# A change to a kernel

A Trainium2 kernel in Tile. Each change is traced through the code before it is run; then its result is given, and at the end why.

## The inputs

From the reference program:

~~~python
D_MODEL = 1024
BATCH = 1
SEQ = 256
DEPTH = 2
GRID_W = 64
CTX_LEN = 256
NORM_EPS = 1e-6
ML_WIDTH = D_MODEL
ML_HEADS = 4
ML_HD = ML_WIDTH // ML_HEADS
ML_CHUNK = 64
ML_M_INIT = -1e30
LRU_WIDTH = D_MODEL
LRU_BLOCKS = 16
LRU_BD = LRU_WIDTH // LRU_BLOCKS
LRU_CONV = 4
LRU_C = 8.0
RW_WIDTH = D_MODEL
RW_HD = 64
RW_HEADS = RW_WIDTH // RW_HD
RW_DECAY_RANK = 64
RW_ICLR_RANK = 64
RW_GATE_RANK = 128
RW_DECAY_SCALE = math.exp(-0.5)
RW_LN_EPS = 64e-5
FFN_HIDDEN = -(-8 * D_MODEL // (3 * 256)) * 256
N_BRANCHES = 3
RW_SPLITS = (RW_WIDTH, RW_WIDTH, RW_WIDTH, 2 * RW_DECAY_RANK, 2 * RW_ICLR_RANK, RW_GATE_RANK)
RW_SEG = 3 * RW_WIDTH + 2 * RW_DECAY_RANK + 2 * RW_ICLR_RANK + RW_GATE_RANK
IN_NAMES = ('ml_q', 'ml_k', 'ml_v', 'ml_o', 'ml_i', 'ml_f', 'lru_x', 'lru_gate', 'rw', 'merge')
IN_SPLITS = (ML_WIDTH, ML_WIDTH, ML_WIDTH, ML_WIDTH, 2 * ML_HEADS, 2 * ML_HEADS, LRU_WIDTH, LRU_WIDTH, RW_SEG, N_BRANCHES * D_MODEL)
IN_WIDTH = sum(IN_SPLITS)
~~~

The reference program's inputs, by name, type and shape:

~~~text
x: float32 [1, 256, 1024]
c: float32 [1, 1024]
ctx: float32 [1, 256, 1024]
c_ctx: float32 [1024]
w_mod: float32 [2, 1024, 6144]
b_mod: float32 [2, 6144]
norm1_w: float32 [2, 1024]
norm2_w: float32 [2, 1024]
w_in: float32 [2, 1024, 12688]
ml_ig_b: float32 [2, 2, 4]
ml_fg_b: float32 [2, 2, 4]
ml_norm_w: float32 [2, 1024]
lru_conv_w: float32 [2, 4, 1024]
lru_conv_b: float32 [2, 1024]
lru_gr_w: float32 [2, 2, 16, 64, 64]
lru_gr_b: float32 [2, 2, 1024]
lru_gi_w: float32 [2, 2, 16, 64, 64]
lru_gi_b: float32 [2, 2, 1024]
lru_lambda: float32 [2, 2, 1024]
rw_mu: float32 [2, 3456]
rw_decay0: float32 [2, 2, 1024]
rw_decay_up: float32 [2, 2, 64, 1024]
rw_iclr0: float32 [2, 2, 1024]
rw_iclr_up: float32 [2, 2, 64, 1024]
rw_gate_up: float32 [2, 128, 1024]
rw_k_k: float32 [2, 1024]
rw_k_a: float32 [2, 1024]
rw_r_k: float32 [2, 1024]
rw_ln_w: float32 [2, 1024]
rw_ln_b: float32 [2, 1024]
out_ml: float32 [2, 1024, 1024]
out_lru: float32 [2, 1024, 1024]
out_rw: float32 [2, 1024, 1024]
w_out: float32 [2, 1024, 1024]
w_ffn_in: float32 [2, 1024, 5632]
w_ffn_out: float32 [2, 2816, 1024]
final_norm_w: float32 [1024]
~~~

## The kernel

This version passes the check below. Parts that the changes do not touch are left out, as marked.

~~~python
import math
from contextlib import ExitStack
import numpy as np
import concourse.bacc as bacc
import concourse.bass as bass
import concourse.tile as tile
from concourse import mybir
from concourse.bass_utils import run_bass_kernel_spmd
F32 = mybir.dt.float32
F32R = mybir.dt.float32r
AF = mybir.ActivationFunctionType
ALU = mybir.AluOpType
# ... lines 13 to 17 left out
KC = 8
S = 256
T = 512
# ... lines 21 to 25 left out
CH = 32
# ... lines 27 to 34 left out
SW = 60
THR = 3100
# ... lines 37 to 51 left out
MB = 1
LAT = 110
# ... lines 54 to 87 left out
def constants():
# ... lines 89 to 105 left out
    sm = np.ones((128, S), np.float32)
# ... lines 107 to 116 left out
def layout(inp):
# ... lines 118 to 123 left out
    vecs = np.zeros((L, 128, NVEC), np.float32)
# ... lines 125 to 132 left out
    for l in range(L):
# ... lines 134 to 162 left out
        for p in range(8):
# ... lines 164 to 169 left out
            for b, n in enumerate(("out_ml", "out_lru", "out_rw")):
                wb(f"mg{b}_{p}", w[:, mgo + 1024 * b + 128 * p:mgo + 1024 * b + 128 * p + 128])
                wb(f"out{b}_{p}", f[n][l][:, 128 * p:128 * p + 128])
# ... lines 173 to 187 left out
    o["cst"] = np.concatenate([c[n] for n, _ in CST], 1)
    return o
class KB:
    def __init__(self, tc, es, A):
        self.tc, self.nc, self.A, self.es = tc, tc.nc, A, es
        self.sd = "left"
        self.cst = self.pool("cst", 1)
        self.pw = self.pool("pw", 2)
        self.ps = self.pool("ps", 2, space=PSUM)
        self.dr = self.pool("dr", 2, space=DRAM)
        nc = self.nc
        c = self.cst.tile([128, NCST], F32, name="cst")
        nc.scalar.dma_start(out=c, in_=A["cst"])
        self.c = {n: c[:, o:o + k] for n, (o, k) in COFF.items()}
        self.ident = self.c["ident"]
        self.cost, self.cols, self.done = 0.0, 0.0, set()
        self.wx, self.nraw = None, 0
        self.now, self.free, self.locks = 0.0, {"V": 0.0, "S": 0.0}, set()
        self.one = self.cst.tile([128, 1], F32, name="one")
        nc.vector.memset(self.one, 1.0)
        self.mhalf = self.cst.tile([128, 1], F32, name="mhalf")
        nc.vector.memset(self.mhalf, -0.5)
    def pool(self, name, bufs, es=None, **kw):
        return (es or self.es).enter_context(self.tc.tile_pool(name=name, bufs=bufs, **{**({} if "space" in kw else {"reuse_waits": "tile"}), **kw}))
    def psum(self, tag, shape, bufs=None):
        return self.ps.tile(shape, F32, name=tag, tag=tag, bufs=bufs)
    def mm(self, n=T):
        return self.psum("mm", [128, n], 2)
    def sm(self, shape):
        return self.psum("sm", shape, 2)
    def two(self):
        return self.psum("u2", [128, 2, T], 1)
    def tr(self, out, x, ident, hd):
        if hd == 0:
            self.nc.tensor.transpose(out, x, ident)
        else:
            self.nc.tensor.matmul(out, x, ident, start=True, stop=True)
    def mmul(self, out, lhsT, rhs, start=True, stop=True, quads=False):
        self.nc.tensor.matmul(out, lhsT, rhs, start=start, stop=stop)
        m, n = 1, 1
        for v in lhsT.shape[1:]:
            m *= v
        for v in rhs.shape[1:]:
            n *= v
        if rhs.dtype == F32R:
            c = 0.42 * n + 3 if n >= 256 else 213
        elif m <= 32:
            c = 12 + 0.4 * n
        elif quads:
            c = 10 + 0.5 * n
        elif m <= 64:
            c = 26 + 0.9 * n
        else:
            c = 1.72 * n if n > 2 else 30
        self.cost += c
        self.cols += n * lhsT.shape[0] / 128
    def took(self, sw=SW):
        r = ("pe", self.cost + sw, self.cols)
        self.cost = self.cols = 0.0
        return r
    def op(self, e, cost, after=0.0):
        self.free[e] = max(self.free[e], self.now + LAT, after) + cost
        return self.free[e]
    def at(self, e, cost):
        return ("on", self.op(e, cost) - SL)
    def end(self, e, cost):
        return ("at", self.op(e, cost) + LAT)
    def weave(self, tasks, cols):
        live = [[g, 0.0, None, False] for g in tasks]
# ... lines 257 to 262 stand in the diff
        eng = mybir.EngineType
        with self.tc.manual_schedule(engines={eng.PE, eng.SP, eng.DVE, eng.Activation, eng.Pool}):
            i = None
            while live:
                if i is None:
# ... lines 268 to 274 stand in the diff
                        tick += TICK
                        slow, count = (1.0 if count > THR else 2.0), 0.0
                    while recent and recent[0][0] < self.now - TICK:
                        recent.pop(0)
                    light = [x for x in ready if x[3]]
                    if light:
                        i = light[0]
                    elif fill in ready:
                        if sum(c for _, c in recent) < cols + (HYS if burst else -HYS):
                            i = fill
                        burst = i is fill
                    i[3] = False
                    if i[2] and i[2][0] == "lock":
                        self.locks.add(i[2][1])
                    i[2] = None
# ... lines 290 to 300 stand in the diff
                        i = None
                    continue
                if k == "spawn":
                    live.insert(live.index(i) + 1, [v[0], 0.0, None, False])
                    continue
                if k == "aside":
                    live.insert(0, [v[0], 0.0, None, True])
                    continue
                if k == "wait":
                    i[1] = self.now + v[0]
# ... lines 311 to 314 left out
                elif k == "lock":
# ... lines 316 to 319 left out
    def split(self, hi, lo, x):
        n = x.shape[-1]
        for a in range(0, n, 512) if len(x.shape) == 2 else (None,):
            i = slice(None) if a is None else (slice(None), slice(a, min(a + 512, n)))
            self.nc.scalar.copy(hi[i], x[i])
            self.nc.vector.tensor_tensor(out=lo[i], in0=x[i], in1=hi[i].bitcast(F32), op=ALU.subtract)
    def rawtile(self):
        self.nraw += 1
        if self.wx is not None and self.nraw % (self.wxn + 2) >= 2:
# ... lines 329 to 338 left out
    def wpart(self, raw, i, n=512, pool=None):
        if pool is None:
            hi, lo = (self.pw.tile([128, 512], F32R, name=x, tag=x, bufs=3) for x in ("whi", "wlo"))
        else:
            hi, lo = (pool.tile([128, 512], F32R, name=x, bufs=4) for x in ("vhi", "vlo"))
        self.split(hi[:, 0:n], lo[:, 0:n], raw[:, 512 * i:512 * i + n])
        return [x.rearrange("p (k c) -> p k c", c=128) for x in (hi, lo)]
# ... lines 346 to 351 left out
    def gemm(self, ps, w, a, t0=0, n=T, start=True, stop=True, koff=0, nk=KC):
# ... lines 353 to 359 left out
    def gemm2(self, pss, blocks, a, t0=0, hooks=None, pool=None, mid=None, raws=None):
        raws = raws or [self.wraw(self.A["wA"][b]) for b in blocks]
        ws = {}
        def run(ns, ks, t0, t1, first, last, hooks):
            for k in ks:
                for n in ns:
# ... lines 366 to 368 left out
                    for i, (x, y) in enumerate(((0, 1), (0, 0), (1, 0))):
                        self.nc.tensor.matmul(pss[n][:, t0:t1], w[x][:, k % 4], a[y][:, k, t0:t1], start=first and k == ks[0] and i == 0, stop=last and k == ks[-1] and i == 2)
                if k in hooks:
                    hooks[k]()
        if mid is not None:
# ... lines 374 to 377 left out
        if hooks is None:
# ... lines 379 to 382 left out
        for n in range(2):
            if pool is None:
                del ws[n, 0]
            run((n,), range(4), S, T, False, True, {})
    def products(self, jobs, h):
# ... lines 388 to 390 left out
        def part(n, i, first=False):
            hi, lo = (self.pw.tile([128, 512], F32R, name=x, tag=x, bufs=3) for x in ("whi", "wlo"))
            x = raw[n][:, 512 * i:512 * i + 512]
            self.nc.scalar.copy(hi, x)
# ... lines 395 to 408 left out
        for n, (_, t0, take) in enumerate(jobs):
# ... lines 410 to 412 left out
            for k in range(KC):
                if k % 4 == 0:
                    yield ("until", ("w", w_id, 2 * n + k // 4))
                for i, (x, y) in enumerate(((0, 1), (0, 0), (1, 0))):
                    self.mmul(ps[:, t0:], w[2 * n + k // 4][x][:, k % 4], h[y][:, k, t0:], start=k == 0 and i == 0, stop=k == KC - 1 and i == 2)
                    yield self.took(0.0)
                if k % 4 == 0 and n + 1 < len(jobs):
                    yield ("aside", part(n + 1, k // 4))
                    if k == 4 and n + 2 < len(jobs):
                        raw.append(self.wraw(self.A["wA"][jobs[n + 2][0]]))
                if k == 3:
                    while self.stores:
                        self.stores.pop(0)()
            yield ("aside", evac(n, ps))
        yield ("until", ("evac", w_id, len(jobs) - 1))
        while self.stores:
            self.stores.pop(0)()
    def params(self, l):
        nc = self.nc
        v = self.cst.tile([128, NVEC], F32, name="vecs", tag="vecs", bufs=1)
# ... lines 433 to 441 left out
        self.hka, self.omka, self.hnw = d[:, 86:94], d[:, 94:102], d[:, 102:110]
        nc.vector.tensor_scalar(self.hka, self.vec("k_a"), 0.5, None, ALU.mult)
        nc.vector.tensor_scalar(self.omka, self.vec("k_a"), -0.5, 1.0, ALU.mult, ALU.add)
# ... lines 445 to 449 left out
    def vec(self, name, j=None):
        o, n = VOFF[name]
        if j is None:
            return self.v[:, o:o + n]
        return self.v[:, o + j:o + j + 1]
    def rw_pools(self, es):
        self.re = self.pool("re", 1, es, side=self.sd)
        self.rl = self.pool("rl", 1, es, side=self.sd)
    def shifted(self, ps, j, ns, out):
# ... lines 459 to 461 left out
        nc.scalar.activation(out=o3, in_=p3, func=AF.Identity, scale=self.omm[:, j:j + 1])
        yield self.at("S", 571)
        for a, b in ((slice(1, S), slice(0, S - 1)), (slice(0, S - 1), slice(1, S))):
            nc.vector.scalar_tensor_tensor(out=o3[:, :, a], in0=p3[:, :, b], scalar=self.hmu[:, j:j + 1], in1=o3[:, :, a], op0=ALU.mult, op1=ALU.add)
            yield self.at("V", 660)
    def tmp(self, shape, tag="tmp", bufs=1):
        return self.re.tile(shape, F32, name=tag, tag=tag, bufs=bufs)
    def stage(self, n=T):
        return self.pw.tile([128, T], F32, name="stage", tag="stage", bufs=SB)
    def low_gemm(self, l, h, hooks=None, mid=None, raws=None):
        ps = self.two()
        pss = [ps[:, 0], ps[:, 1]]
        self.gemm2(pss, [(l, BLK[n]) for n in ("dd", "ad")], h, hooks=hooks, mid=mid, raws=raws)
        return pss
    def rw_low(self, l, pss):
        nc = self.nc
        V, SC = nc.vector, nc.scalar
        re, rl = self.re, self.rl
        self.low = {}
        for i, n in enumerate(("dd", "ad")):
            x, xd = (re.tile([128, T], F32, name=t, tag=t) for t in (("kap", "th"), ("bp", "ah"))[i])
            yield from self.shifted(pss[i], 24 + i, 2, x)
            if n == "dd":
                SC.activation(out=x, in_=x, func=AF.Tanh)
# ... lines 486 to 490 left out
            for d, (a, b) in enumerate(((x, xd), (xd, x))):
                hi = re.tile([128, T], F32R, name="lowhi", tag="al")
                st = rl.tile([128, T], F32R, name=f"{n}{d}")
                SC.copy(st[0:64], a[0:64])
                yield self.at("S", 520)
                SC.copy(hi[64:128], b[64:128])
                yield self.at("S", 520)
                V.tensor_tensor(out=st[64:128], in0=b[64:128], in1=hi[64:128].bitcast(F32), op=ALU.subtract)
                yield self.at("V", 602)
                self.low[n].append(st)
        self.done.add(("low", l))
    def rw_gd(self, l, t0):
        def take(ps):
            x = self.stage()
            yield from self.shifted(ps[:, t0:], 26, (T - t0) // S, x[:, t0:])
            self.nc.scalar.activation(out=x[:, t0:], in_=x[:, t0:], func=AF.Tanh, scale=0.5)
# ... lines 507 to 513 stand in the diff
            self.done.add(("gd", l))
            return None
        return ((l, BLK["gd"]), t0, take)
    def rw_gate(self, l, t0):
        nc = self.nc
        self.gate = self.dr.tile([128, KC, T], F32, name="gate")
        yield ("until", ("gd", l))
# ... lines 521 to 529 stand in the diff
            nc.vector.tensor_tensor(out=lo, in0=x, in1=hi.bitcast(F32), op=ALU.subtract)
            yield self.end("V", 602)
        store = None
# ... lines 533 to 539 stand in the diff
                yield ("wait", GWT)
            y = self.rl.tile([128, T], F32, name="gy", tag="Y", bufs=2)
            nc.scalar.copy(y[:, t0:], gp[:, t0:])
            store = lambda p=p, y=y: nc.sync.dma_start(out=self.gate[:, p, t0:], in_=y[:, t0:])
            yield self.at("S", 478)
        store()
        self.done.add(("gate", l))
    def rw_proj(self, l, q, ctx_out):
        pd = self.pd[q] = self.dr.tile([128, 3, 2, T], F32, name="pd", bufs=4)
        def job(j, i, n, m, ts):
            def take(ps):
                x = self.stage()
                yield from self.shifted(ps[:, ts:], m, (T - ts) // S, x[:, ts:])
                def store():
                    self.nc.sync.dma_start(out=pd[:, i, j, ts:], in_=x[:, ts:])
                    if (j, i) == (1, 2):
                        self.done.add(("proj", l, q))
                return store
            return ((l, BLK[f"{n}{2 * q + j}"]), ts, take)
        for j in range(2):
            for i, n in enumerate("kvr"):
                yield job(j, i, n, (8, 16, 0)[i] + 2 * q + j, S if n == "r" and not ctx_out else 0)
    def rw_prep(self, l, u, ctx_out):
        nc = self.nc
        V, G, SC = nc.vector, nc.gpsimd, nc.scalar
        rl, re = self.rl, self.re
        q, s = u // 2, u % 2
        yo = bool(s or ctx_out)
        n = 64 if yo else 32
        ts = slice(S * s, S * s + S)
        yield ("until", ("low", l))
        yield ("until", ("load", l, u))
        if u > 2:
            yield ("until", ("chain", l, u - 3))
        k, r, v, w = self.loaded.pop(u)
        kap = re.tile([128, 2, S], F32, name="kap")
# ... lines 576 to 584 stand in the diff
            ah, al = (re.tile([128, 512], F32R, name=n) for n in ("ah", "al"))
            SC.copy(ah, x)
            yield self.at("S", 520)
            V.tensor_tensor(out=al, in0=x, in1=ah.bitcast(F32), op=ALU.subtract)
            yield self.end("V", 602)
            return ah, al
        def low(w, x, m):
            ps = self.sm([128, 2, S])
            for d in range(2):
                c = slice(256 * m + 128 * d, 256 * m + 128 * d + 128)
                self.mmul(ps[:, d], w[0][:, c], x[d][:, ts], True, False)
                self.mmul(ps[:, d], w[1][:, c], x[d][:, ts], False, True)
            return ps
        def wtanh(j, zw):
            p = 2 * q + j
            th = re.tile([128, 2, S], F32, name="th")
            for d in range(2):
                SC.activation(out=th[:, d], in_=zw[:, d], func=AF.Tanh, scale=0.5, bias=self.hdec[:, 8 * d + p:8 * d + p + 1])
                yield self.at("S", 358)
            return th
        def decay(j, th, za):
            p = 2 * q + j
            at = re.tile([128, 2, S], F32, name="at")
# ... lines 608 to 615 stand in the diff
            yield self.at("V", 335)
            pp = re.tile([128, 2, 8, 33], F32, name="pp")
            V.memset(pp[:, 0, :, 0:1], 1.0)
            V.memset(pp[:, 1, :, 32:33], 1.0)
            for d in range(2):
                SC.activation(out=pp[:, d, :, 1 - d:33 - d], in_=ct(th[:, d]), func=AF.Exp, scale=-0.5 * DSC)
                yield self.at("S", 307)
# ... lines 623 to 630 stand in the diff
            V.tensor_copy(PL[:, j, 1, ::-1], pp[:, 1, :, 0:1])
            yield self.at("V", 150)
            return th, at, pp, kt
        def rows(j, x):
            p = 2 * q + j
            ko, bo = 32 * j, 32 - 32 * j
            cs, at, pp, kt = x
            V.scalar_tensor_tensor(out=at, in0=at, scalar=1.0, in1=kap[:, j:j + 1].broadcast_to([128, 2, S]), op0=ALU.add, op1=ALU.mult)
            yield self.at("V", 602)
            bk = re.tile([128, 2, 8, 64], F32, name="bk", bufs=2)
            for d in range(2):
                f = (lambda x: x[:, ::-1, ::-1]) if d else (lambda x: x)
                V.tensor_tensor(out=f(bk[:, d, :, ko:ko + 32]), in0=ct(kt[:, d]), in1=ct(cs[:, d]), op=ALU.mult)
                yield self.at("V", 335)
                V.scalar_tensor_tensor(out=f(bk[:, d, :, bo:bo + 32]), in0=ct(at[:, d]), scalar=0.5, in1=ct(cs[:, d]), op0=ALU.mult, op1=ALU.mult)
                yield self.at("V", 335)
                V.tensor_tensor(out=f(kr[:, j, d, :, 0:32]), in0=ct(kap[:, j]), in1=pp[:, d, :, d:32 + d], op=ALU.mult)
                yield self.at("V", 335)
                if yo:
                    o = kr[:, j, d, :, 32:64]
                    V.tensor_tensor(out=o[:, ::-1] if d else o, in0=ct(r[:, j]), in1=pp[:, d, :, 1 - d:33 - d], op=ALU.mult)
                    yield self.at("V", 335)
            if yo:
                V.tensor_tensor(out=bp[:, j], in0=kt[:, 0], in1=kt[:, 1], op=ALU.add)
                yield self.at("V", 335)
                V.scalar_tensor_tensor(out=bp[:, j], in0=r[:, j], scalar=self.vec("r_k", p), in1=bp[:, j], op0=ALU.mult, op1=ALU.mult)
                yield self.at("V", 396)
            yield ("at", self.free["V"] + LAT)
# ... lines 659 to 664 stand in the diff
                        for hd in range(2):
                            R, o = slice(64 * hd, 64 * hd + 64), 64 * (hd ^ j)
                            self.mmul(pss[j][o:o + 64, c, 0:n], bks[j][R, d, c], kr[R, j, d, c, 0:n], quads=True)
                    yield self.took(0.0)
                mk = self.c["masks"][:, 64 * d:64 * d + n]
# ... lines 670 to 675 stand in the diff
                    b = 64 * x + 32 - 32 * j
                    nc.sync.dma_start(out=sc1[x, j].rearrange("q s t -> s q t"), in_=Am[b:b + 32, j, :, :, 0:32].rearrange("p d c t -> p (d c) t"))
        sq = self.tmp([128, 2, S])
        for j in range(2):
# ... lines 680 to 685 stand in the diff
        yield self.took()
        rn = re.tile([128, 8], F32, name="rn")
        V.tensor_scalar(rn, ss.rearrange("p a b -> p (a b)"), 1e-24, None, ALU.max)
        t = self.op("V", 80)
        G.tensor_tensor(out=rn, in0=rn, in1=self.mhalf.broadcast_to([128, 8]), op=ALU.pow)
        t = self.op("G", PW, t + LAT)
# ... lines 692 to 701 stand in the diff
        yield ("pe", 440, 512)
# ... lines 703 to 715 stand in the diff
                th = yield from wtanh(1, zw)
            x = yield from decay(j, th, za)
            if not j:
                w = self.rw_aux(l, 2 * q + 1)
            bk = yield from rows(j, x)
            bks.append(bk)
# ... lines 722 to 780 stand in the diff
        self.nc.sync.dma_start(out=x, in_=self.A["aux"][l, p])
        return x
    def rw_load(self, l, ctx_out):
        nc, re = self.nc, self.re
        for u in range(8):
            q, s = u // 2, u % 2
            yo = bool(s or ctx_out)
            ts = slice(S * s, S * s + S)
            yield ("until", ("proj", l, q))
            if u:
                yield ("until", ("rows", l, u - 1))
            yield ("wait", 2500)
            kr = re.tile([128, 2, 2, S], F32, name="kr0")
            v = re.tile([128, 2, S], F32, name="v0", bufs=2)
            nc.sync.dma_start(out=kr[:, 0], in_=self.pd[q][:, 0, :, ts])
            x = self.rw_aux(l, 2 * q)
            if yo:
                nc.sync.dma_start(out=kr[:, 1], in_=self.pd[q][:, 2, :, ts])
            nc.sync.dma_start(out=v, in_=self.pd[q][:, 1, :, ts])
            self.loaded[u] = (kr[:, 0], kr[:, 1], v, x)
            yield ("wait", 3500)
            self.done.add(("load", l, u))
    def rw_solve(self, l, u, Am, sc1):
        nc, G, re = self.nc, self.nc.gpsimd, self.re
        if u:
            yield ("until", ("solve", l, u - 1))
        yield ("wait", DMW)
        N = re.tile([64, 32, 32], F32, name="N")
        nc.sync.dma_start(out=N, in_=sc1.rearrange("x h q s t -> (x h q) s t"))
        yield ("wait", DML)
        et = re.tile([64, 256], F32, name="et")
        for i in range(1, 31):
            w = 31 - i
            tv = et[:, 0:i * w].rearrange("p (a b) -> p a b", b=w)
            G.tensor_tensor(out=tv, in0=N[:, 0:i, i:i + 1].broadcast_to([64, i, w]), in1=N[:, i:i + 1, i + 1:32].broadcast_to([64, i, w]), op=ALU.mult)
            yield ("on", self.op("G", 130 + 1.74 * i * w) - 1500)
            G.tensor_tensor(out=N[:, 0:i, i + 1:32], in0=N[:, 0:i, i + 1:32], in1=tv, op=ALU.subtract)
            yield ("on", self.op("G", 149 + 2.1 * i * w) - 1500)
        G.memset(N.rearrange("p s t -> p (s t)")[:, 0:1024:33], -1.0)
        yield ("on", self.op("G", 100) + LAT)
        sc2 = self.dr.tile([2, 2, 16, 32, 32], F32, name="sc2")
        nc.sync.dma_start(out=sc2.rearrange("x h q s t -> (x h q) s t"), in_=N)
        yield ("wait", DML)
        for hd in range(2):
            for j in range(2):
                b = 64 * hd + 32 - 32 * j
                nc.sync.dma_start(out=Am[b:b + 32, j, :, :, 0:32].rearrange("p d c t -> p (d c) t"), in_=sc2[hd, j].rearrange("q s t -> s q t"))
        self.ready[u] = self.now + DMR
        self.done.add(("solve", l, u))
    def rw_chain(self, l, n, ctx_out, emit):
        nc = self.nc
        V, G, SC = nc.vector, nc.gpsimd, nc.scalar
        rl, re = self.rl, self.re
        yield ("until", ("prep", l, n))
        yield ("until", ("solve", l, n))
        u = self.unit.pop(n)
        yo = bool(n % 2 or ctx_out)
        if yo and n > 1 and (ctx_out or n > 3):
            yield ("until", ("tail", l, n - 2 if ctx_out else n - 4))
        yield ("at", self.ready[n])
        q, s = n // 2, n % 2
        kr, Am, bkT, PL, UV = (u[x] for x in ("kr", "Am", "bkT", "PL", "UV"))
        Sp = self.state if s else None
        yo = bool(s or ctx_out)
        HJ = [(hd, j) for hd in range(2) for j in range(2)]
        R = [slice(64 * hd, 64 * hd + 64) for hd in range(2)]
        def X(hd, j):
            return R[hd ^ j]
        def U(hd, j):
            b = 64 * (hd ^ j) + 32 - 32 * j
            return slice(b, b + 32)
        def Q(hd, j):
            return slice(64 * hd + 32 * j, 64 * hd + 32 * j + 32)
        Y = rl.tile([128, 8, 64], F32, name="Y", bufs=2) if yo else None
        def tokens(i):
            x = self.psum("xy", [128, 2, 64], 1)
            one = i == 0 and Sp is None
            for d in range(2):
# ... lines 859 to 865 stand in the diff
        for i in range(8):
            last = s == 1 and i == 7
            y = None
            if Sp is not None:
                for d in range(2):
                    for hd, j in HJ:
                        self.mmul(x[U(hd, j), d], kr[R[hd], j, d, i, 0:32], Sp[R[hd], j, d], start=False, stop=d == 1)
                yield self.took()
            xs = rl.tile([128, 2, 64], F32, name="xs", bufs=2)
            V.tensor_copy(xs, x)
            t = self.op("V", 198)
            if not last and Sp is not None:
                sd = rl.tile([128, 2, 2, 64], F32, name="sd")
                V.tensor_tensor(out=sd, in0=Sp, in1=PL[:, :, :, i].broadcast_to([128, 2, 2, 64]), op=ALU.mult)
                self.op("V", 335)
            if yo:
                if "sc" in self.locks:
                    yield ("lock", "sc")
                self.locks.add("sc")
                y = self.psum("sc", [128, 2, 64], 1)
                if Sp is not None:
                    for d in range(2):
                        for hd, j in HJ:
                            self.mmul(y[Q(hd, j), d], kr[R[hd], j, d, i, 32:64], Sp[R[hd], j, d], start=d == 0, stop=False)
                    yield self.took(0.0)
            yield ("at", t + LAT + WAIT[0])
            u2 = self.two()
            us, sp = (u2[:, :, 128 * a:128 * a + 128].rearrange("p j (d v) -> p j d v", v=64) for a in range(2))
            for d in range(2):
                for hd, j in HJ:
                    self.mmul(us[U(hd, j), j, d], Am[U(hd, j), j, d, i, 0:32], xs[U(hd, j), d])
            yield self.took()
# ... lines 898 to 907 stand in the diff
                yield self.took(0.0)
            yield ("at", max(self.free[e] for e in "VS") + LAT + WAIT[1])
            Sn = None
            if not last:
# ... lines 912 to 918 stand in the diff
                    V.tensor_copy(Sn, sp)
                else:
                    V.tensor_tensor(out=Sn, in0=sp, in1=sd, op=ALU.add)
            snt = self.op("V", 335) + LAT + WAIT[2]
# ... lines 923 to 929 stand in the diff
                    V.tensor_copy(o, y)
                else:
                    V.tensor_tensor(out=o, in0=y, in1=o, op=ALU.add)
                self.op("V", 198)
                self.locks.discard("sc")
            yield ("at", snt)
            Sp = Sn
        self.state = Sp
        self.done.add(("chain", l, n))
        if yo:
            yield ("spawn", self.rw_tail(l, n, Y, u["bv"], emit))
    def rw_tail(self, l, u, Y, bv, emit):
        nc = self.nc
        V, G, SC = nc.vector, nc.gpsimd, nc.scalar
        re = self.rl
        q, s = u // 2, u % 2
        m = re.tile([128, 8], F32, name="m")
        V.tensor_reduce(m, Y, AX.X, ALU.add)
        V.tensor_scalar(m, m, -1.0 / 64, None, ALU.mult)
        yield self.at("V", 670)
        V.tensor_tensor(out=Y, in0=Y, in1=m[:, :, None].broadcast_to([128, 8, 64]), op=ALU.add)
        yield self.at("V", 602)
        sq = re.tile([128, 8, 64], F32, name="ysq", tag="ysq")
        SC.activation(out=sq, in_=Y, func=AF.Square)
        yield self.at("S", 520)
        vr = re.tile([128, 8], F32, name="var")
        V.tensor_reduce(vr, sq, AX.X, ALU.add)
        V.tensor_scalar(vr, vr, 1.0 / 64, 64e-5, ALU.mult, ALU.add)
        yield self.at("V", 670)
        G.tensor_tensor(out=vr, in0=vr, in1=self.mhalf.broadcast_to([128, 8]), op=ALU.pow)
        yield ("on", self.op("G", 1500))
        V.tensor_tensor(out=Y, in0=Y, in1=vr[:, :, None].broadcast_to([128, 8, 64]), op=ALU.mult)
        ts = slice(S * s, S * s + S)
        gt = re.tile([128, 2, S], F32, name="gt", tag="ysq")
# ... lines 964 to 966 left out
        yield ("lock", "sc")
        yt = self.psum("sc", [128, 2, S], 1)
        for c in range(8):
            for hd in range(2):
                R = slice(64 * hd, 64 * hd + 64)
                self.mmul(yt[R, :, 32 * c:32 * c + 32], Y[:, c], self.ident[:, R])
        yield self.took()
        for j in range(2):
            p = 2 * q + j
            V.scalar_tensor_tensor(out=bv[:, j], in0=yt[:, j], scalar=self.vec("ln_w", p), in1=bv[:, j], op0=ALU.mult, op1=ALU.add)
            yield self.at("V", 396)
        self.locks.discard("sc")
        for j in range(2):
            p = 2 * q + j
            V.scalar_tensor_tensor(out=gt[:, j], in0=bv[:, j], scalar=self.vec("ln_b", p), in1=gt[:, j], op0=ALU.add, op1=ALU.mult)
            yield self.at("V", 396)
        emit(q, s, gt)
        self.done.add(("tail", l, u))
# ... lines 985 to 992 left out
        return self.cst.tile([128, NMOD, 2], F32, name="modv", tag="modv", bufs=2)
    def mod(self, l, mv, b, rounds, half=None):
        nc = self.nc
        for r in rounds:
            ps = self.psum("xy", [128, 256], 1)
            for k in range(KC):
                w = self.rawtile()
                src = self.A["wM"][l, 128 * k:128 * k + 128]
                if half is None:
# ... lines 1002 to 1012 left out
            for i in range(2):
                nc.tensor.transpose(tp[:, i], ms[:, 128 * i:128 * i + 128], self.ident)
            for i in range(1 if half is None else 2):
                if half is None:
                    n, c = 4, slice(8 * r, 8 * r + 8)
                else:
                    n, c = 2, slice(8 * i + 4 * half, 8 * i + 4 * half + 4)
                nc.vector.tensor_tensor(
                    out=mv[:, c].rearrange("p (q b) c -> p q b c", b=2),
                    in0=tp.rearrange("p b (q x) -> p q b x", x=32)[:, n * i:n * i + n, :, 0:2],
                    in1=b[:, c].rearrange("p (q b) -> p q b", b=2)[:, :, :, None].broadcast_to([128, n, 2, 2]),
                    op=ALU.add)
            yield
    def norm_sum(self, x, k, t0, t1=T, pool=None, eng=None):
        if k == 0:
            self.nsq = pool.tile([128, T], F32, name="nsq", bufs=1)
        nsq = self.nsq[:, t0:t1]
        sq = self.stage()[:, t0:t1] if k else nsq
        self.nc.scalar.activation(out=sq, in_=x[:, k, t0:t1], func=AF.Square)
# ... lines 1032 to 1035 left out
        if k >= KC - 2:
            self.nc.tensor.matmul(self.nps[0:32, t0:t1], self.one.broadcast_to([128, 32]), nsq if k < KC - 1 else sq, start=k == KC - 2, stop=k == KC - 1)
    def norm_root(self, t0, t1=T):
        for _ in self.norm_steps(t0, t1):
            pass
    def norm_steps(self, t0, t1=T):
        nc = self.nc
        V, G = nc.vector, nc.gpsimd
# ... lines 1044 to 1052 left out
        G.tensor_tensor(out=r[:, b0:b1], in0=r[:, b0:b1], in1=self.mhalf.broadcast_to([128, b1 - b0]), op=ALU.pow)
# ... lines 1054 to 1057 left out
    def norm(self, x, t0, t1, new, scale, shift, hh, hl, perm=False, ks=range(KC)):
        nc = self.nc
        V, G, SC = nc.vector, nc.gpsimd, nc.scalar
        rb = self.nrb
        ss = range(t0 // S, t1 // S)
        for i, k in enumerate(ks):
            one = len(ss) == 1
# ... lines 1065 to 1089 left out
    def spill(self, t0, out, func=None, scale=1.0):
# ... lines 1091 to 1099 left out
    def spill_now(self, t0, out, func=None, scale=1.0):
# ... lines 1101 to 1109 left out
        V = nc.vector
# ... lines 1111 to 1117 left out
        V.tensor_tensor(out=z, in0=e, in1=den, op=ALU.mult)
        V.tensor_tensor(out=z2, in0=z, in1=z, op=ALU.mult)
# ... lines 1120 to 1123 left out
        V.tensor_tensor(out=acc, in0=acc, in1=z, op=ALU.mult)
        V.tensor_scalar(e, lam, -1.0, 0.0, ALU.mult, ALU.max)
        V.scalar_tensor_tensor(out=acc, in0=acc, scalar=2.0, in1=e, op0=ALU.mult, op1=ALU.add)
        V.tensor_scalar(self.spn, acc, -4.0, None, ALU.mult)
        V.tensor_scalar(self.spp, acc, 4.0, None, ALU.mult)
    def lru(self, l, g, src, ctx_out, yd):
        nc = self.nc
        V, G, SC = nc.vector, nc.gpsimd, nc.scalar
        l1 = self.l1
        t0 = 0 if ctx_out else S
        a = l1.tile([128, 2, 2, T], F32, name="la")
        th = l1.tile([128, 2, 2, T], F32, name="lth")
        iu = l1.tile([128, 2, 2, T], F32, name="liu")
        ge = l1.tile([128, 2, T], F32, name="lge")
        for jj in range(2):
# ... lines 1139 to 1158 left out
            for d in range(2):
                c = slice(8 * d + j, 8 * d + j + 1)
                z = []
                for w in range(2):
                    zp = self.sm([128, T])
                    for b in range(2):
                        R = slice(64 * b, 64 * b + 64)
                        nc.tensor.matmul(zp[R], lw[R, d, w], u[R], start=True, stop=True)
                    z.append(zp)
                R = l1.tile([128, T], F32, name="lz")
# ... lines 1169 to 1177 left out
        SC.activation(out=th.rearrange(f), in_=th.rearrange(f), func=AF.Sqrt)
# ... lines 1179 to 1193 left out
    def ml_gates(self, l, src):
        nc = self.nc
        V, SC = nc.vector, nc.scalar
        i, f, e, lf, Fc, G, on = (self.m2.tile([128, T], F32, name=f"W{x}", bufs=MB)[0:36] for x in ("00", "10", "01", "11", "02", "12", "03"))
# ... lines 1198 to 1202 left out
        SC.activation(out=e, in_=f, func=AF.Abs)
        SC.activation(out=e, in_=e, func=AF.Exp, scale=-1.0)
        SC.activation(out=e, in_=e, func=AF.Ln, bias=1.0)
        V.scalar_tensor_tensor(out=lf, in0=f, scalar=0.0, in1=e, op0=ALU.min, op1=ALU.subtract)
# ... lines 1207 to 1215 left out
        V.tensor_tensor(out=i, in0=i, in1=Fc, op=ALU.subtract)
        scan(G, i, ALU.max, -1e30)
        V.tensor_tensor(out=f, in0=Fc, in1=G, op=ALU.add)
# ... lines 1219 to 1228 left out
        SC.activation(out=self.em, in_=tp[:, 1], func=AF.Exp, scale=-1.0)
    def ml_head(self, l, hd, src, ctx_out, yd):
        nc = self.nc
        V, G, SC = nc.vector, nc.gpsimd, nc.scalar
        m1, m2 = self.m1, self.m2
        t0 = 0 if ctx_out else S
# ... lines 1235 to 1251 left out
        for sb in range(4):
# ... lines 1253 to 1256 left out
            for d in range(2):
                W = m2.tile([128, T], F32, name=f"W{d}{sb}", bufs=MB)
# ... lines 1259 to 1302 left out
    def merge_load(self, yd, t0, pool):
        nc = self.nc
        res = ([], [])
        for k in range(KC):
            raw = pool.tile([128, T], F32, name="yraw", bufs=2)
            nc.sync.dma_start(out=raw[:, t0:], in_=yd[:, k, t0:])
            hi, lo = (pool.tile([128, T - t0], F32R, name=n, bufs=KC * T // (T - t0)) for n in ("yhi", "ylo"))
# ... lines 1310 to 1330 left out
def hybrid_kernel(tc, A, out):
    nc = tc.nc
    with ExitStack() as es:
        K = KB(tc, es, A)
        V, SC = nc.vector, nc.scalar
# ... lines 1336 to 1386 left out
        for l in range(L):
            last = l == L - 1
            ctx_out = not last
# ... lines 1390 to 1450 left out
            with ExitStack() as e1:
# ... lines 1452 to 1461 left out
                for k in range(KC):
                    V.tensor_scalar(acc[:, k, t0:], acc[:, k, t0:], 0.5, None, ALU.mult)
                    hi, lo = (py.tile([128, T - t0], F32R, name=n, bufs=KC * T // (T - t0)) for n in ("yhi", "ylo"))
# ... lines 1465 to 1626 left out
~~~

## The check

Each version is built for the chip and then run in the instruction-level simulator with its race detector on. The run must end, and the outputs must be finite and agree with the reference within bounds. A version can fail by a data race, a semaphore race, a deadlock, NaN or inf, wrong values, a read of memory that it has not written, or a refusal by the build. The simulator fills memory that was never written with NaN and refuses most reads of bytes that still belong to an earlier tile. Tile gives a tile its slot at its first write; tiles of one tag take their slots in the order in which the code first writes them, while other ready work may be reordered; a deadlock over slots is found when the kernel is built.

## Change 1, to the kernel above

~~~diff
--- before.py
+++ after.py
@@ -257,6 +257,7 @@
         fill = live[-1]
         self.now, recent = 0.0, []
         self.free = {"V": 0.0, "S": 0.0, "G": 0.0}
+        import collections; self.stat=collections.Counter(); self.slowt=0
         tick, slow, count, burst = TICK, 1.0, 0.0, False
         def can(c):
             return c is None or (c[1] not in self.locks if c[0] == "lock" else c in self.done)
@@ -268,7 +269,10 @@
                     ok = [x for x in live if can(x[2])]
                     ready = [x for x in ok if x[1] <= self.now]
                     if not ready:
-                        self.now = min(x[1] for x in ok)
+                        nx=min(ok,key=lambda x:x[1]); d=nx[1]-self.now; fr=nx[0].gi_frame; g=nx[0]
+                        while g.gi_yieldfrom is not None: g=g.gi_yieldfrom; fr=g.gi_frame
+                        self.stat[(g.__name__, fr.f_lineno, 'fill' if fill in [x for x in live if not can(x[2])] else 'fillwait')]+=d
+                        self.now = nx[1]
                         continue
                     i = ready[0]
                     while self.now > tick:
@@ -290,11 +294,12 @@
                 try:
                     k, *v = next(i[0])
                 except StopIteration:
-                    live.remove(i)
+                    live.remove(i);
+                    if i is fill: print('fill done at', self.now)
                     i = None
                     continue
                 if k == "pe":
-                    self.now += v[0] * slow
+                    self.now += v[0] * slow; self.slowt+=v[0]*(slow-1)
                     count += v[1]
                     recent.append((self.now, v[1]))
                     if i is fill:
@@ -507,7 +512,7 @@
             yield self.at("S", 520)
             self.nc.vector.tensor_scalar(x[:, t0:], x[:, t0:], 0.5, 0.5, ALU.mult, ALU.add)
             yield self.at("V", 335)
-            self.gd = self.rl.tile([128, 2, T], F32R, name="gd", tag="UV", bufs=2)
+            self.gd = self.rl.tile([128, 2, T], F32R, name="gd", tag="UV0", bufs=2)
             self.split(self.gd[:, 0, t0:], self.gd[:, 1, t0:], x[:, t0:])
             self.op("S", 520)
             yield self.end("V", 602)
@@ -521,9 +526,9 @@
         raw = self.rl.tile([128, 1024], F32, name="gup", tag="bkT", bufs=2)
         nc.sync.dma_start(out=raw, in_=self.A["gup"][l])
         yield ("wait", 4500)
-        w = self.rl.tile([128, 2, KC, 128], F32R, name="gw", tag="UV", bufs=2)
+        w = [self.rl.tile([128, KC, 128], F32R, name="gw", tag=x, bufs=2) for x in ("UV0", "UV1")]
         for i in range(2):
-            hi, lo = (w[:, x, 4 * i:4 * i + 4].rearrange("p k c -> p (k c)") for x in range(2))
+            hi, lo = (x[:, 4 * i:4 * i + 4].rearrange("p k c -> p (k c)") for x in w)
             x = raw[:, 512 * i:512 * i + 512]
             nc.scalar.copy(hi, x)
             yield self.at("S", 520)
@@ -533,7 +538,7 @@
         for p in range(KC):
             gp = self.psum(("sc", "xy")[p % 2], [128, T], 1)
             for i, (v, g) in enumerate(((0, 1), (0, 0), (1, 0))):
-                self.mmul(gp[:, t0:], w[:, v, p], self.gd[:, g, t0:], start=i == 0, stop=i == 2)
+                self.mmul(gp[:, t0:], w[v][:, p], self.gd[:, g, t0:], start=i == 0, stop=i == 2)
             yield self.took()
             if store:
                 store()
@@ -576,9 +581,7 @@
         kr = rl.tile([128, 2, 2, 8, 64], F32, name="kr", bufs=3)
         Am = rl.tile([128, 2, 2, 8, 64], F32, name="Am", bufs=3)
         PL = rl.tile([128, 2, 2, 8, 1], F32, name="PL", bufs=3)
-        bv = None
-        if yo:
-            bp = re.tile([128, 2, S], F32, name="bp")
+        bp = None
         def ct(x):
             return x.rearrange("p (c t) -> p c t", t=CH)
         def axsplit(x):
@@ -608,8 +611,9 @@
             for d in range(2):
                 SC.activation(out=at[:, d], in_=za[:, d], func=AF.Tanh, scale=0.5, bias=self.hicl[:, 8 * d + p:8 * d + p + 1])
                 yield self.at("S", 358)
-            V.tensor_scalar(th, th, 1.0, None, ALU.add)
-            yield self.at("V", 335)
+            self.locks.discard("sm")
+            SC.activation(out=th, in_=th, func=AF.Identity, bias=self.one)
+            yield self.at("S", 520)
             V.tensor_tensor_scan(th[:, 0], self.c["scanm"], th[:, 0], 0.0, ALU.mult, ALU.add)
             yield self.at("V", 335)
             V.tensor_tensor_scan(th[:, 1, ::-1], self.c["scanm"], th[:, 1, ::-1], 0.0, ALU.mult, ALU.add)
@@ -623,8 +627,8 @@
             SC.activation(out=th, in_=th, func=AF.Exp, scale=0.5 * DSC)
             self.op("S", 520)
             kt = re.tile([128, 2, S], F32, name="kt")
-            V.tensor_scalar(kt, at, self.hka[:, p:p + 1], self.omka[:, p:p + 1], ALU.mult, ALU.add)
-            yield self.at("V", 456)
+            SC.activation(out=kt, in_=at, func=AF.Identity, scale=self.hka[:, p:p + 1], bias=self.omka[:, p:p + 1])
+            yield self.at("S", 520)
             V.tensor_tensor(out=kt, in0=kt, in1=k[:, j:j + 1].broadcast_to([128, 2, S]), op=ALU.mult)
             yield self.at("V", 602)
             V.tensor_copy(PL[:, j, 0], pp[:, 0, :, 32:33])
@@ -659,6 +663,7 @@
             return bk
         def chunks(bks):
             for d in range(2):
+                yield ("lock", "sm")
                 pss = [self.sm([128, 8, 64]) for _ in range(2)]
                 for c in range(8):
                     for j in range(2):
@@ -670,6 +675,7 @@
                 for j in range(2):
                     V.tensor_tensor(out=Am[:, j, d, :, 0:n], in0=pss[j][:, :, 0:n], in1=mk[:, None, :].broadcast_to([128, 8, n]), op=ALU.mult)
                     self.op("V", 68 + 8 * n / 0.96)
+                self.locks.discard("sm")
                 yield ("at", self.free["V"] + LAT)
             for j in range(2):
                 for x in range(2):
@@ -680,6 +686,7 @@
             SC.activation(out=sq[:, j], in_=k[:, j], func=AF.Square, scale=self.vec("k_k", 2 * q + j))
             yield self.end("S", 358)
         w = yield from axsplit(w)
+        yield ("lock", "sm")
         ss = self.sm([128, 4, 2])
         for b in range(4):
             self.mmul(ss[:, b], sq[:, b // 2, 128 * (b % 2):128 * (b % 2) + 128], self.c["bones"])
@@ -692,10 +699,12 @@
         zw = low(w, self.low["dd"], 0)
         yield self.took()
         th = yield from wtanh(0, zw)
+        self.locks.discard("sm")
         yield ("on", t)
         rb = self.tmp([128, 8, 64])
         V.tensor_copy(rb, rn[:, :, None].broadcast_to([128, 8, 64]))
         yield self.end("V", 335)
+        yield ("lock", "sm")
         nps = self.sm([128, 2, S])
         for b in range(4):
             nc.tensor.transpose(nps[:, b // 2, 128 * (b % 2):128 * (b % 2) + 128], rb[:, 2 * b:2 * b + 2].rearrange("p a b -> p (a b)"), self.ident)
@@ -703,13 +712,21 @@
         for j in range(2):
             V.scalar_tensor_tensor(out=kap[:, j], in0=k[:, j], scalar=self.vec("k_k", 2 * q + j), in1=nps[:, j], op0=ALU.mult, op1=ALU.mult)
             yield (self.end if j else self.at)("V", 396)
+        self.locks.discard("sm")
         sc1 = self.dr.tile([2, 2, 16, 32, 32], F32, name="sc1")
         bks = []
         for j in range(2):
             if j:
                 w = yield from axsplit(w)
+                yield ("lock", "sm")
                 zw = low(w, self.low["dd"], 0)
                 yield self.took()
+            else:
+                if u:
+                    yield ("until", ("prep", l, u - 1))
+                if yo:
+                    bp = re.tile([128, 2, S], F32, name="bp")
+                yield ("lock", "sm")
             za = low(w, self.low["ad"], 1)
             yield self.took()
             if j:
@@ -722,59 +739,74 @@
             if j:
                 self.done.add(("rows", l, u))
         yield from chunks(bks)
+        yield ("spawn", self.rw_solve(l, u, Am, sc1))
+        yield ("spawn", self.rw_tok(l, u, ctx_out, bks, bp, v, dict(kr=kr, Am=Am, PL=PL)))
+    def rw_tok(self, l, u, ctx_out, bks, bp, v, unit):
+        nc = self.nc
+        V, G, SC = nc.vector, nc.gpsimd, nc.scalar
+        rl = self.rl
+        yo = bool(u % 2 or ctx_out)
+        PL = unit["PL"]
+        HJ = [(hd, j) for hd in range(2) for j in range(2)]
+        R = [slice(64 * hd, 64 * hd + 64) for hd in range(2)]
         for j in range(2):
             G.tensor_tensor(out=bks[j], in0=bks[j], in1=PL[:, j].broadcast_to([128, 2, 8, 64]), op=ALU.mult)
-            t = self.op("G", 1855)
-        yield ("spawn", self.rw_solve(l, u, Am, sc1))
+            t = self.op("G", 1904, self.free["V"])
+        vr = self.tmp([128, 8, 2, 32], "kt")
+        SC.copy(vr[:, ::-1, :, ::-1].rearrange("p c j t -> p j c t"), v.rearrange("p j (c t) -> p j c t", t=CH))
+        self.op("S", 615)
         if u == 0:
             yield ("until", ("gate", l))
         if u > 1:
             yield ("until", ("chain", l, u - 2))
-        yield ("at", t + LAT)
-        bkT = rl.tile([128, 2, 2, 8, 64], F32, name="bkT", bufs=2)
-        def quads(e, out, ps, rows=slice(0, 64)):
-            for hd in range(2):
-                for p in range(2):
-                    x = ps[64 * p + rows.start:64 * p + rows.stop, :, 64 * hd:64 * hd + 64]
-                    (SC.copy if e == "S" else V.tensor_copy)(out(hd, p), x)
-                    yield self.at(e, 334 if e == "V" else 264)
-        def tokens(x):
-            ps = self.sm([128, 4, 128])
-            for m in range(4):
-                nc.tensor.transpose(ps[:, m], x[:, 128 * m:128 * m + 128], self.ident)
-            return ps
-        for j in range(2):
-            for d in range(2):
-                ps = tokens(bks[j][:, d].rearrange("p c t -> p (c t)"))
-                yield ("pe", 440, 512)
-                yield from quads("SV"[d], lambda hd, p: bkT[64 * (hd ^ j):64 * (hd ^ j) + 64, j, d, p::2], ps)
+        UV = [rl.tile([128, 2, 8, 64], F32, name=f"UV{j}", bufs=2) for j in range(2)]
+        for d in range(2):
+            yield ("lock", "sm")
+            ps = self.sm([128, 8, 64])
+            for c in range(8):
+                for hd, j in HJ:
+                    b = 64 * (hd ^ j) + 32 * j
+                    x = vr[R[hd], c, j] if d else v[R[hd], j, CH * c:CH * c + CH]
+                    self.mmul(ps[b:b + 32, c], x, self.ident[R[hd], R[hd]])
+            yield self.took()
+            for j in range(2):
+                SC.copy(UV[j][:, d], ps)
+                t1 = self.at("S", 582)
+                if j:
+                    self.locks.discard("sm")
+                yield t1
+        bv = None
         if yo:
             if u > 1 and (ctx_out or u > 3):
                 yield ("until", ("tail", l, u - 2 if ctx_out else u - 4))
             bv = rl.tile([128, 2, S], F32, name="bv", bufs=2)
+            yield ("lock", "sm")
             bps = self.sm([128, 2, S])
             for hd in range(2):
-                self.mmul(bps[64 * hd:64 * hd + 64], self.c["bones"][:, hd:hd + 1].broadcast_to([128, 64]), bp)
+                self.mmul(bps[R[hd]], self.c["bones"][:, hd:hd + 1].broadcast_to([128, 64]), bp)
             self.cost /= 2
             yield self.took()
             V.tensor_tensor(out=bv, in0=bps, in1=v, op=ALU.mult)
-            yield self.at("V", 602)
-        UV = rl.tile([128, 2, 2, 8, 64], F32, name="UV", bufs=2)
-        vs = []
+            self.locks.discard("sm")
+            yield self.at("V", 691)
+        yield ("at", t + LAT)
+        bkT = rl.tile([128, 2, 2, 8, 64], F32, name="bkT", bufs=2)
         for d in range(2):
-            x = self.tmp([128, 8, 2, 32], "kt" if d else "tmp")
-            SC.copy((x[:, ::-1, :, ::-1] if d else x).rearrange("p c j t -> p j c t"), v.rearrange("p j (c t) -> p j c t", t=CH))
-            vs.append(x)
-            yield self.end("S", 520)
-        for d in range(2):
-            ps = tokens(vs[d].rearrange("p c j t -> p (c j t)"))
-            yield ("pe", 440, 512)
+            yield ("lock", "sm")
+            pss = [self.sm([128, 8, 64]) for _ in range(2)]
+            for c in range(8):
+                for j in range(2):
+                    for hd in range(2):
+                        o = 64 * (hd ^ j)
+                        self.mmul(pss[j][o:o + 64, c], bks[j][R[hd], d, c], self.ident[R[hd], R[hd]], quads=True)
+            yield self.took()
             for j in range(2):
-                def rows(hd, p):
-                    b = 64 * (hd ^ j) + 32 * j
-                    return UV[b:b + 32, j, d, p::2]
-                yield from quads("SV"[d], rows, ps, slice(32 * j, 32 * j + 32))
-        self.unit[u] = dict(kr=kr, Am=Am, bkT=bkT, PL=PL, UV=UV, bv=bv)
+                SC.copy(bkT[:, j, d], pss[j])
+                t1 = self.at("S", 582)
+                if j:
+                    self.locks.discard("sm")
+                yield t1
+        self.unit[u] = dict(unit, bkT=bkT, UV=UV, bv=bv)
         self.done.add(("prep", l, u))
     def rw_aux(self, l, p):
         x = self.re.tile([128, 512], F32, name="ax", bufs=2)
@@ -859,7 +891,7 @@
                 for hd, j in HJ:
                     b = 64 * (hd ^ j) + 32 * j
                     v = slice(b, b + 32)
-                    self.mmul(x[U(hd, j), d], Am[v, j, d, i, 0:32], UV[v, j, d, i], start=d == 0 or one, stop=one)
+                    self.mmul(x[U(hd, j), d], Am[v, j, d, i, 0:32], UV[j][v, d, i], start=d == 0 or one, stop=one)
             return x
         x = tokens(0)
         yield self.took()
@@ -898,10 +930,10 @@
             for hd, j in HJ:
                 b = U(hd, j)
                 if j:
-                    SC.copy(UV[b, j, :, i], us[b, j])
+                    SC.copy(UV[j][b, :, i], us[b, j])
                     self.op("S", 158)
                 else:
-                    V.tensor_copy(UV[b, j, :, i], us[b, j])
+                    V.tensor_copy(UV[j][b, :, i], us[b, j])
                     self.op("V", 198)
             if i < 7:
                 x = tokens(i + 1)
@@ -912,7 +944,7 @@
                 for d in range(2):
                     for j in range(2):
                         for hd in range(2):
-                            self.mmul(sp[R[hd], j, d], bkT[X(hd, j), j, d, i], UV[X(hd, j), j, d, i], quads=True)
+                            self.mmul(sp[R[hd], j, d], bkT[X(hd, j), j, d, i], UV[j][X(hd, j), d, i], quads=True)
                 yield self.took()
                 Sn = rl.tile([128, 2, 2, 64], F32, name="Sn", bufs=2)
                 if Sp is None:
@@ -923,7 +955,7 @@
             if yo:
                 for d in range(2):
                     for hd, j in HJ:
-                        self.mmul(y[Q(hd, j), d], Am[X(hd, j), j, d, i, 32:64], UV[X(hd, j), j, d, i], start=Sp is None, stop=Sp is None or d == 1)
+                        self.mmul(y[Q(hd, j), d], Am[X(hd, j), j, d, i, 32:64], UV[j][X(hd, j), d, i], start=Sp is None, stop=Sp is None or d == 1)
                 yield self.took()
                 o = Y[:, i:8 - i:7 - 2 * i] if i < 4 else (Y[:, i:6 - i:7 - 2 * i] if i < 7 else Y[:, ::-7])
                 if i < 4:
~~~

### Trace

1. Hunks in order.
- `weave`: counters, frame inspection and a print on the host side; no instruction.
- `rw_gd`: `gd` [128,2,T] moves to tag `UV0`, bufs 2.
- `rw_gate`: `gw` splits into two [128,8,128] tiles, tags `UV0` and `UV1`; the indices follow.
- `rw_prep` head: `bp` allocation is deferred; `bv` leaves.
- `decay`: `discard("sm")`; `th+1` and `kt` move to ScalarE Identity with pointer bias and scale.
- `chunks`, `ss`, `zw`, `nps`, `za`: lock and discard of `"sm"`.
- `j == 0` branch: waits for `("prep", l, u-1)`, allocates `bp`.
- Tail becomes `rw_tok`: `vr` on tag `kt`, `UV0`/`UV1` filled by identity matmuls into `sm` and whole-tile ScalarE copies, then `bv`, then `bkT` by identity matmuls.
- `rw_chain`: `UV[v, j, ...]` becomes `UV[j][v, ...]`.

2. Does the instrumentation break the build? `nx[0]` is a live generator, and in `rw_prep` and `rw_tok` every `yield from` targets a generator, so `gi_yieldfrom` gives one with `gi_frame` and `__name__`. `self.now = nx[1]` equals the old minimum.

3. Tag sizes and slots. `gd` is 2·512·4 = 4096 B, `gw` is 8·128·4 = 4096 B, `UV[j]` is 2·8·64·4 = 4096 B. Two tags × 2 × 4 KiB = 16 KiB, equal to the old 2 × 8 KiB. `UV0` holds `gd` and `gw[0]`; `UV1` holds `gw[1]`. Unit 0 writes `UV` only after `("until", ("gate", l))`, when all gate matmuls are emitted. Unit u>1 waits for `chain u-2`, whose slot it takes. `w[v][:, p]` is [128,128], hi for v=0 and lo for v=1, as before.

4. ScalarE rewrites. `Identity(th + one)` with `self.one` [128,1], memset at start. `Identity(hka·at + omka)` is the old mult-then-add. The Trainium skill, ScalarE: Activation LUTs, states that scale and bias may be per-partition pointers applied as one fused multiply-add, and identity is in every table set.

5. Lock pairing in `rw_prep`. Lock before `ss`; `ss` read by `rn`, `zw` by `wtanh`, discard. Lock, `nps`, `kap`, discard. j=0: lock, `za`, discard in `decay` after the two `at` reads. j=1: lock, `zw`, `za` (two slots of two), `wtanh`, discard in `decay`. `chunks`: lock, two tiles, readers, discard. In `rw_tok` each discard follows the last reader's emission and precedes the yield. Each holder finishes without an `until` inside the lock, so `ok` is not emptied by it. The `elif k == "lock"` body (316 to 319) is left out. The filler shown uses `mm`, not `sm`.

6. Slot cycles from overlapping `rw_tok(u)` with `rw_prep(u+1)`.
- `bk` (bufs 2), `bp`, `kt`: prep u+1 writes these in `decay`/`rows`, after `("until", ("prep", l, u-1))`, which `rw_tok` sets at its end. All readers (`bps`, `bkT` matmuls, `vr` matmuls) are emitted earlier.
- `vr` on `kt`: the last `kt` readers in `rows(1)` are already emitted.
- Before the wait prep u+1 writes `kap`, `tmp`, `ah`, `al`, `th`, `rn`: none read by `rw_tok`. The old `tmp` copy of `v` is gone.
- `v0` bufs 2: load u+2 needs `("rows", l, u+1)`, which needs prep u, so the last read `in1=v` is emitted first.
- `bkT`: first written after the gate and chain waits, as `gup` shares the tag.
- `kr`, `Am`, `PL` bufs 3 under `chain u-3`.
No circular `until`: tok u needs chain u-2 and tail u-2 or u-4, which need only earlier units. `bp` is assigned before `rows` runs, and the closure sees it.

7. Is `UV` fully written before it is read? For (hd,j): b = 64·(hd^j)+32·j gives (0,0)→0, (0,1)→96, (1,0)→64, (1,1)→32. All four quadrants, c = 0..7, 64 columns each: `ps` [128,8,64] (2 KiB, one bank) is whole. `SC.copy(UV[j][:, d], ps)` reads written bytes only. The U rows of `UV[j]` receive the other j's values and are overwritten by `UV[j][b, :, i]` in trip i before the `X(hd, j)` reads. `tokens(i+1)` reads v rows only.

8. Values. d=0: lhsT `v[R[hd], j, 32c:32c+32]` is [64,32], rhs the identity block [64,64]; output rows are tokens, columns head channels, at rows b. The old path put chunk c = 2m+p, rows 32j..32j+32, columns 64hd into `UV[b.., j, d, c]`: the same. d=1: `vr` uses the old reversed copy, indexed `[c, j]`. `bkT`: lhsT `bks[j][R[hd], d, c]` [64,64] gives [t, channel] at o = 64·(hd^j), c in natural order, matching `bkT[64*(hd^j).., j, d, p::2]`. Both halves of each `pss[j]` are written. `mmul` defaults to start and stop, so each output overwrites; later starts clear bits, not data. The `G` scaling of `bks` follows the `chunks` reads and precedes these reads by tile dependency.

9. Do the new matmuls conflict in a PSUM bank? The Trainium skill, PSUM, states that different row tiles cannot write the same bank at once and software must order them; the measured collision is for one bank × quadrant, and different quadrants of a bank may be used together. Two TensorE instructions get queue order only.
- `UV` loop: row tile hd=0 (partitions 0-63) writes quadrants 0 and 3; hd=1 (64-127) writes quadrants 2 and 1, on every c. No quadrant sees two row tiles within a tile.
- `bkT` loop: `pss[0]` hd0→0-63, hd1→64-127; `pss[1]` hd0→64-127, hd1→0-63. Fixed per tile, again disjoint.
- Across slot reuse: `sm` rotates two banks. A new tile's first write follows the release of the earlier tile, which depends on its ScalarE or VectorE reader, itself behind those matmuls; the d=0 and d=1 maps are also equal.
- Tile positions: rows 0 or 64 for both operands, columns 0/32/64/96, as the Trainium skill, TensorE, requires.
- Each `ps` is read by ScalarE alone, so no two-engine read of a bank.
The suspicion closes on the quadrant arithmetic.

10. Removed block. `quads` and `tokens` go with their yields, which only shape emission order; `("at", t + LAT)` is kept before `bkT`. The gate, chain and tail waits remain. `self.op("G", 1904, self.free["V"])` matches `op(e, cost, after)`. Changed emission order on GpSimd (scaling beside `rw_solve`) adds no wait on a later instruction. SBUF and PSUM totals do not grow.

11. Weighing. No certain fault appears. The riskiest new access is the `UV` matmul, with two row tiles in one bank, closed by `b = 64 * (hd ^ j) + 32 * j`. Next is a slot deadlock from the overlap, closed by `yield ("until", ("prep", l, u - 1))`, with the unseen lock body as residual doubt. The instrumentation leaves results intact. The forecast is a pass.

Verdict before the run: it passes the check (chance of passing: 72 in 100).

### Result

The version deadlocked.

~~~text
DeadlockException: Deadlock detected!
Tile vecs_17690 (needed by I-17691, InstDMACopy from kernel.py::438) is waiting for a slot of tag 'vecs' (without tag= or offset=, a tile's tag is its name) of pool 'cst' (bufs=1); all of that tag's slots are held by vecs_212.
Tile ysq_7302 (needed by I-7303, InstActivation from kernel.py::985) is waiting for a slot of tag 'ysq' (without tag= or offset=, a tile's tag is its name) of pool 'rl' (bufs=1); all of that tag's slots are held by gt_6840.
Tile sm_7338 (needed by I-7341, InstMatmult from kernel.py::226) is waiting for a slot of tag 'sm' (without tag= or offset=, a tile's tag is its name) of pool 'ps' (bufs=2); all of that tag's slots are held by sm_7331, sm_7337.
If the tiles on a line above must be live at the same time, raise bufs= for their tag or give some of them another tag.
  line 1654, in kernel: with tile.TileContext(nc) as tc:
~~~

## Trying a fix

`ysq_7302` is the square tile of one `rw_tail`, stopped on ScalarE. The only `ysq` slot is held by `gt_6840` of an earlier tail, whose last accesses lie beyond `yield ("lock", "sc")`. `sm_7338` is the second tile of a `quads=True` pair. Its matmul stops TensorE, since readers of `sm_7331` sit on ScalarE behind the square or on VectorE behind its reduction. The earlier tail's `yt` matmuls come later on TensorE: a cycle. Moving preparation into `rw_tok` lets chains follow closely and likely keep taking "sc" ahead of the waiting tail; `rw_chain` awaits only tail n - 2. `vecs_17690` is likely a consequence. A repair must emit all of one tail's `ysq` accesses before the next tail's square. A lock round the tail does so for both values of `ctx_out` without more memory.

~~~diff
--- before.py
+++ after.py
@@ -976,4 +976,5 @@
         re = self.rl
         q, s = u // 2, u % 2
+        yield ("lock", "tail")
         m = re.tile([128, 8], F32, name="m")
         V.tensor_reduce(m, Y, AX.X, ALU.add)
@@ -1014,4 +1015,5 @@
             yield self.at("V", 396)
         emit(q, s, gt)
+        self.locks.discard("tail")
         self.done.add(("tail", l, u))
     def cond(self, es):
~~~

A second tail now emits nothing until the first has emitted its last `gt` access, so the square waits only on earlier work. The lock is taken before "sc", and no printed holder of "sc" waits for a tail, so the two cannot close a circle. `Y` and `bv` keep two slots under the existing tail waits. The remaining risks are the left-out lock body and another order fault between `rw_tok` and the chains hidden by this one. Chance of passing: 72 in 100.

The patched version passed the check.

The pass confirms that serialising the tails ends the deadlock; the patched version was not run on a chip. The patch cures the fault and keeps the change. It gives up the overlap of a tail's first steps, on `m` and `Y`, with the tail before it. The same lock covers the one-slot tags `m` and `var`. "`rw_chain` awaits only tail n - 2" holds with `ctx_out`; otherwise it is n - 4. That "sc" starved the earlier tail was not shown. "A repair must emit" is too strong: the message also names more slots or another tag, and neither was run. `emit` is not printed, so that it makes its last access to `gt` before it returns, and with it before the lock is dropped, rests on left-out lines, as does the lock body in `weave`.

## Why change 1 failed

The rule comes from code and message: the build deadlocks when an access to the tile that holds the slot depends, through data or queue order, on an instruction that is itself held up by the next tile's wait for that slot. Under `manual_schedule` each engine keeps the emitted order, and the Trainium skill, PSUM, states that the ScalarE and VectorE queues are strict FIFO.

The lines of `rw_tail` also stand in the kernel before change 1, which passes, guarded there by no printed wait on the previous tail, so apparently only by emission timing.

On a chip. The build stops while the instructions are being ordered, so no program exists and nothing reaches a chip.

The trace in hindsight. No step visited `rw_tail`. Step 6 listed only the tags of `rw_prep`, `rw_tok`, their loads and the chain inputs, and closed with "No circular `until`: tok u needs chain u-2 and tail u-2 or u-4". That tests the host-side waits, not the engine queues. It assumed that unchanged tasks stay safe when the schedule shifts.

The printed code showed the gap: `tag="ysq"` twice in a pool of `bufs=1`, a `lock` yield while `gt` is live, and no wait on the previous tail. Whether the overlap occurs depends on timing constants, some left out, but the hazard earned a place among the risks.

Step 10 is right that the yields shape emission order, but wrong to dismiss that with "only": emission order decides queue order under `manual_schedule`. Step 11 did name a slot deadlock from the overlap, but ranked it second and wrongly held it closed by `yield ("until", ("prep", l, u - 1))`, which does not hold back a second tail.

The sizes in step 3 and the rows 0, 96, 64, 32 in step 7 recount correctly. Step 9's two row tiles in one bank also stand in the patched version; the chip case is not run.

To carry over. When a change alters task overlap or pacing in a hand-ordered schedule, list every tag whose slots can all be held across a yield, in untouched tasks too. Then check that no remaining access to a held tile can come to depend, through data or queue order, on work stuck behind the next tile's first write.
